# A change to a kernel

A Trainium2 kernel in Tile. Each change is traced through the code before it is run; then its result is given, and at the end why.

## The inputs

From the reference program:

~~~python
D_MODEL = 1024
BATCH = 1
SEQ = 512
DEPTH = 2
CTX_LEN = 256
GRID_W = 64
D_MIX = D_MODEL
D_S5 = D_MIX // 2
D_LRU = D_MIX - D_S5
S5_GROUP_CH = 16
S5_GROUPS = D_S5 // S5_GROUP_CH
S5_STATE = 64
LRU_HEADS = 8
LRU_HEAD_DIM = D_LRU // LRU_HEADS
LRU_CONV = 4
LRU_PAD = (2, 1)
LRU_C = 8.0
D_FF = 2816
FFN_CONV = 3
N_DIR = 2
N_MOD = 6
LN_EPS = 1e-6
DEEPNORM_ALPHA = (2 * DEPTH) ** 0.25
DEEPNORM_BETA = (8 * DEPTH) ** -0.25
kernel_name = "hybrid_s5_rglru_convffn_deepnorm_dit"
~~~

The reference program's inputs, by name, type and shape:

~~~text
x: float32 [1, 512, 1024]
c: float32 [1, 1024]
ctx: float32 [1, 256, 1024]
c_ctx: float32 [1024]
w_mod: float32 [2, 1024, 6144]
b_mod: float32 [2, 6144]
w_in: float32 [2, 1024, 1536]
s5_lam_re: float32 [2, 2, 32, 64]
s5_lam_im: float32 [2, 2, 32, 64]
s5_log_dt: float32 [2, 2, 32]
s5_b_re: float32 [2, 2, 32, 64, 16]
s5_b_im: float32 [2, 2, 32, 64, 16]
s5_c_re: float32 [2, 2, 32, 16, 64]
s5_c_im: float32 [2, 2, 32, 16, 64]
s5_d: float32 [2, 512]
s5_w_glu: float32 [2, 512, 512]
s5_b_glu: float32 [2, 512]
lru_conv_w: float32 [2, 4, 512]
lru_conv_b: float32 [2, 512]
lru_w_a: float32 [2, 2, 8, 64, 64]
lru_b_a: float32 [2, 2, 512]
lru_w_x: float32 [2, 2, 8, 64, 64]
lru_b_x: float32 [2, 2, 512]
lru_lam: float32 [2, 2, 512]
w_out: float32 [2, 1024, 1024]
ln1_g: float32 [2, 1024]
ln1_b: float32 [2, 1024]
ffn_w_up: float32 [2, 1024, 5632]
ffn_conv_w: float32 [2, 3, 3, 2816]
ffn_conv_b: float32 [2, 2816]
ffn_w_down: float32 [2, 2816, 1024]
ln2_g: float32 [2, 1024]
ln2_b: float32 [2, 1024]
~~~

## The kernel

This version passes the check below.

~~~python
import itertools
import math
from contextlib import ExitStack
import numpy as np
import concourse.bacc as _bacc
import concourse.bass as bass
import concourse.tile as tile
from concourse import mybir
from concourse._compat import with_exitstack
from concourse.bass_utils import run_bass_kernel_spmd
from concourse.masks import make_identity
F32 = mybir.dt.float32
F32R = mybir.dt.float32r
I32 = mybir.dt.int32
AF = mybir.ActivationFunctionType
ALU = mybir.AluOpType
MUL, ADD, SUB = ALU.mult, ALU.add, ALU.subtract
DEPTH = 2
D = 1024
KC = 8
LAT, CTX = 512, 256
NT = LAT + CTX
DFF = 2816
NCH = DFF // 128
EPS = 1e-6
ALPHA = (2 * DEPTH) ** 0.25
MAGIC = 12582912.0
LOG2E = 1.4426950408889634
LN2_HI = 0.693359375
LN2_LO = -2.12194440054690583e-4
PI2_1 = 6.28125
PI2_2 = float(np.float32(np.int64((2 * math.pi - 6.28125) * 2**21) / 2**21))
PI2_3 = float(np.float32(2 * math.pi - PI2_1 - PI2_2))
PI_LO = 3.1415925
@with_exitstack
def body(ctx: ExitStack, tc: tile.TileContext, a, out):
    nc = tc.nc
    V, S, G, PE = nc.vector, nc.scalar, nc.gpsimd, nc.tensor
    cp = ctx.enter_context(tc.tile_pool(name="cp", bufs=1))
    sb = ctx.enter_context(tc.tile_pool(name="sb", bufs=1))
    pp = ctx.enter_context(tc.tile_pool(name="pp", bufs=1, space=bass.MemoryType.PSUM))
    dp = ctx.enter_context(tc.tile_pool(name="dp", bufs=1, space=bass.MemoryType.DRAM))
    count = [0]
    where = [""]
    slots = {}
    def arena(pool, dt, **sizes):
        count[0] += 1
        t = pool.tile([128, 256 * sum(sizes.values())], dt, name=f"ar{count[0]}", tag="_".join(sizes))
        o = 0
        for n, kb in sizes.items():
            slots[n] = t, o, dt
            o += 256 * kb
    def several(prefix, n, kb):
        return {f"{prefix}{i}": kb for i in range(n)}
    arena(sb, F32R, **several("h", 16, 3))
    arena(sb, F32R, **several("w", 8, 4))
    arena(sb, F32, r0=4, r1=4, m0=4, m1=4, v0=4, v1=4, e=12, u=12, t0=3, t1=3, t2=3, gr=2, gs=2, f0=1)
    for n, like in (("v", "v0"), ("t", "t0"), ("f1", "t2")):
        slots[n] = slots[like]
    slots["f1"] = (slots["t2"][0], slots["t2"][1] + 512, F32)
    phases = ctx.enter_context(ExitStack())
    def phase(q, c, a_, b):
        phases.close()
        pool = phases.enter_context(tc.tile_pool(name="ph", bufs=1, reuse_waits="tile"))
        for dt, names, kb in ((q, [f"q{i}" for i in range(6)], 3), (c, ["c0", "c1"], 3), (a_, [f"a{i}" for i in range(4)], 4), (b, ["b"], 8)):
            for n in names:
                arena(pool, dt, **{n: kb})
    phase(F32, F32, F32, F32)
    banks_t = pp.tile([128, 8, 512], F32, name="banks", tag="banks")
    def carve(t, o, shape):
        n = int(np.prod(shape[1:]))
        v = t[0:shape[0], o:o + n]
        if len(shape) > 2:
            ax = " ".join(f"x{i}" for i in range(len(shape) - 1))
            v = v.rearrange(f"p ({ax}) -> p {ax}", **{f"x{i}": n for i, n in enumerate(shape[1:])})
        return v
    def new(slot, shape, dt=F32):
        t, o, has = slots[slot]
        assert has == dt, (slot, dt)
        return carve(t, o, shape)
    def const(name, shape, dt=F32):
        count[0] += 1
        return cp.tile(list(shape), dt, name=f"{name}_{count[0]}", tag=name)
    def psum(b, shape=(128, 512)):
        return carve(banks_t.rearrange("p b x -> p (b x)"), 512 * (6 if b == "pv" else int(b[1])), shape)
    def ring(*slots):
        it = itertools.cycle(slots)
        return lambda shape, dt=F32: new(next(it), shape, dt)
    def first_then(first, slots):
        it = itertools.chain(first, itertools.cycle(slots))
        return lambda shape, dt=F32: new(next(it), shape, dt)
    def banks(*slots):
        it = itertools.cycle(slots)
        def get():
            s = next(it)
            return psum(s) if isinstance(s, str) else s
        return get
    def dram(name, shape):
        return dp.tile(list(shape), F32, name=name, tag=name)
    def small(shape):
        count[0] += 1
        return cp.tile(list(shape), F32, name=f"{where[0]}_st_{count[0]}", tag="st", bufs=10)
    load = nc.sync.dma_start
    ident = const("ident", [128, 128])
    make_identity(nc, ident)
    mask = const("mask", [128, 16])
    for t in range(4):
        V.tensor_copy(mask[32 * t:32 * t + 32, :], ident[32 * t:32 * t + 32, 32 * t:32 * t + 16])
    halfpi = const("halfpi", [128, 1])
    V.memset(halfpi, math.pi / 2)
    mhalf = const("mhalf", [128, 1])
    V.memset(mhalf, -0.5)
    def split(src, hi, lo, lo_eng):
        S.activation(hi, src, AF.Copy)
        lo_eng.tensor_tensor(lo, src, hi.bitcast(F32), op=SUB)
    def mm3(ps, w, x, nk, first=True, last=True):
        for k in range(nk):
            wh, wl = w(k)
            xh, xl = x(k)
            PE.matmul(ps, wh, xh, start=first and k == 0, stop=False)
            PE.matmul(ps, wh, xl, start=False, stop=False)
            PE.matmul(ps, wl, xh, start=False, stop=last and k == nk - 1)
    raws = ring("r0", "r1")
    def halves(src, hi, lo, lo_eng=None):
        raw = raws(hi.shape)
        load(raw, src)
        split(raw, hi, lo, lo_eng or G)
        return hi, lo
    def wcols(slots, dram2d, col):
        sh = [128, KC, 128]
        return halves(dram2d[:, col:col + 128].rearrange("(k p) c -> p k c", p=128), slots(sh, F32R), slots(sh, F32R))
    class Stack:
        def __init__(self, t):
            self.t, self.p = t, 0
        def __call__(self, shape, dt=F32):
            n = int(np.prod(shape[1:]))
            v = carve(self.t, self.p, shape)
            self.p += n
            if dt != F32:
                v = v.bitcast(dt)
            return v
    def exp_acc(al, p, x, shape):
        mark = al.p
        xc, k, r, ki = al(shape), al(shape), al(shape), al(shape, I32)
        V.tensor_scalar(xc, x, -87.3, 88.72, op0=ALU.max, op1=ALU.min)
        V.tensor_scalar(k, xc, LOG2E, MAGIC, op0=MUL, op1=ADD)
        V.tensor_scalar(k, k, -MAGIC, None, op0=ADD)
        V.scalar_tensor_tensor(r, k, -LN2_HI, xc, op0=MUL, op1=ADD)
        V.scalar_tensor_tensor(r, k, -LN2_LO, r, op0=MUL, op1=ADD)
        V.tensor_scalar(p, r, 1 / 5040.0, None, op0=MUL)
        for c in (1 / 720.0, 1 / 120.0, 1 / 24.0, 1 / 6.0, 0.5, 1.0):
            V.scalar_tensor_tensor(p, p, c, r, op0=ADD, op1=MUL)
        V.tensor_scalar(ki, k, 127.0, 8388608.0, op0=ADD, op1=MUL)
        V.scalar_tensor_tensor(p, p, 1.0, ki.bitcast(F32), op0=ADD, op1=MUL)
        V.scalar_tensor_tensor(p, x, -87.3, p, op0=ALU.is_ge, op1=MUL)
        al.p = mark
        return p
    def reduce_angle(al, r, th, shape):
        mark = al.p
        k = al(shape)
        V.tensor_scalar(k, th, 1 / (2 * math.pi), MAGIC, op0=MUL, op1=ADD)
        V.tensor_scalar(k, k, -MAGIC, None, op0=ADD)
        V.scalar_tensor_tensor(r, k, -PI2_1, th, op0=MUL, op1=ADD)
        V.scalar_tensor_tensor(r, k, -PI2_2, r, op0=MUL, op1=ADD)
        V.scalar_tensor_tensor(r, k, -PI2_3, r, op0=MUL, op1=ADD)
        V.tensor_scalar(r, r, -PI_LO, PI_LO, op0=ALU.max, op1=ALU.min)
        al.p = mark
        return r
    def cos_sin(al, c, s, r, shape):
        mark = al.p
        ab = al(shape)
        V.scalar_tensor_tensor(ab, r, -1.0, r, op0=MUL, op1=ALU.max)
        S.activation(s, r, AF.Sin)
        S.activation(c, ab, AF.Sin, bias=halfpi, scale=-1.0)
        al.p = mark
    def cmul(o_re, o_im, a_re, a_im, b_re, b_im, t1, t2, e=None):
        e = e or V
        e.tensor_tensor(t1, a_re, b_re, op=MUL)
        e.tensor_tensor(t2, a_im, b_im, op=MUL)
        e.tensor_tensor(o_re, t1, t2, op=SUB)
        e.tensor_tensor(t1, a_re, b_im, op=MUL)
        e.tensor_tensor(t2, a_im, b_re, op=MUL)
        e.tensor_tensor(o_im, t1, t2, op=ADD)
    craw = new("t0", [16, 128])
    load(craw[0:8, :], a["c"].rearrange("o (k p) -> (o k) p", p=128))
    load(craw[8:16, :], a["c_ctx"].rearrange("(k p) -> k p", p=128))
    csig = new("t1", [16, 128])
    S.activation(csig, craw, AF.Sigmoid)
    V.tensor_mul(csig, csig, craw)
    cps = psum("p5", [128, 16])
    PE.transpose(cps, csig, ident[:16, :16])
    cond = const("cond", [128, KC, 32])
    V.memset(cond, 0.0)
    V.tensor_copy(cond[:, :, 0:2], cps.rearrange("p (v k) -> p k v", v=2))
    modc = [const(f"modc{l}", [128, 32, 2]) for l in range(DEPTH)]
    gd = [dram(f"gd{l}", [2, 2, D]) for l in range(DEPTH)]
    def row_of(l, q, row_ring):
        where[0] = f"mod{l}{q}"
        row = row_ring([128, 2, 256])
        bm = a["b_mod"][l, 2048 * q:2048 * q + 2048].rearrange("(h t j) -> t h j", h=2, t=4)
        for t in range(4):
            load(row[32 * t:32 * t + 32], bm[t].partition_broadcast(32))
        return row
    def mods(l, q, raw_ring, row_ring, bank):
        ps = bank().rearrange("p (h j) -> p h j", h=2)
        row = None if row_ring is raw_ring else row_of(l, q, row_ring)
        for h in range(2):
            for kc in range(KC):
                where[0] = f"mod{l}{q}"
                raw = raw_ring([128, 1024])
                load(raw, a["w_mod"][l, 128 * kc:128 * kc + 128, 2048 * q + 1024 * h:2048 * q + 1024 * h + 1024])
                for t in range(4):
                    PE.matmul(ps[32 * t:32 * t + 32, h, :], cond[:, kc, :], raw[:, 256 * t:256 * t + 256],
                              start=kc == 0, stop=kc == KC - 1, tile_position=(0, 32 * t))
                yield
        where[0] = f"mod{l}{q}"
        if row is None:
            row = row_of(l, q, row_ring)
        V.tensor_add(row, ps, row)
        if q > 0:
            for t in range(4):
                load(gd[l][q - 1, :, 256 * t:256 * t + 256], row[32 * t:32 * t + 2, q - 1, :])
        tp = bank().rearrange("p (i r) -> p i r", i=4)
        hs = {0: (0, 1), 1: (1,), 2: (0,)}[q]
        for h in hs:
            for j in range(2):
                PE.transpose(tp[:, 2 * h + j, :], row[:, h, 128 * j:128 * j + 128], ident)
        for h in hs:
            base = {0: 8 * h, 1: 16, 2: 24}[q]
            add = 1.0 if q == 2 or (q == 0 and h == 1) else 0.0
            for j in range(2):
                V.tensor_scalar(modc[l][:, base + j:base + 8:2, :],
                                tp[:, 2 * h + j, :].rearrange("p (t w) -> p t w", w=32)[:, :, 0:2], add, None, op0=ADD)
    def run(gen, n=99):
        for _ in range(n):
            if next(gen, 1):
                return
    def ln_scalars(src):
        st = small([128, 2, 6])
        V.bn_stats(st[:, 0, :], src[:, 0:512])
        V.bn_stats(st[:, 1, :], src[:, 512:1024])
        mv = small([128, 4])
        V.bn_aggr(mv[:, 0:2], st)
        V.tensor_scalar(mv[:, 2:3], mv[:, 1:2], EPS, None, op0=ADD)
        G.tensor_tensor(mv[:, 2:3], mv[:, 2:3], mhalf, op=ALU.pow)
        return mv[:, 0:1], mv[:, 2:3], mv[:, 3:4]
    def normalize(dst, src):
        mean, rstd, nmr = ln_scalars(src)
        G.tensor_scalar(nmr, mean, rstd, -1.0, op0=MUL, op1=MUL)
        S.activation(dst, src, AF.Identity, bias=nmr, scale=rstd)
    def new_features():
        return [[new(f"h{2 * k + i}", [128, NT], F32R) for i in range(2)] for k in range(KC)]
    def to_features(zs, t0, v, hT, shc, scc, l, bank, fulls):
        n = 128 * len(zs)
        cs = slice(128 * t0, 128 * t0 + n)
        nk = 512 // n
        for k0 in range(0, KC, nk):
            tp = bank()
            for k in range(k0, k0 + nk):
                for i, z in enumerate(zs):
                    o = n * (k - k0) + 128 * i
                    PE.transpose(tp[:, o:o + 128], z[:, 128 * k:128 * k + 128], ident)
            for k in range(k0, k0 + nk):
                src = tp[:, n * (k - k0):n * (k - k0) + n]
                sc, sh = modc[l][:, scc + k, v:v + 1], modc[l][:, shc + k, v:v + 1]
                hi, lo = (x[:, cs] for x in hT[k])
                full = fulls([128, n])
                S.activation(full, src, AF.Identity, bias=sh, scale=sc)
                S.activation(hi, full, AF.Copy)
                (G if k % 4 == 0 else V).tensor_tensor(lo, full, hi.bitcast(F32), op=SUB)
    def project(ps, w, hT, cs):
        mm3(ps, lambda k: (w[0][:, k, :], w[1][:, k, :]), lambda k: (hT[k][0][:, cs], hT[k][1][:, cs]), KC)
    LATS, CTXS = slice(0, LAT), slice(LAT, NT)
    def columns(l, bank):
        where[0] = f"cols{l}"
        al = Stack(new("b", [128, 2048]))
        rows = al([128, 3, 128])
        r0 = rows[:, 0, :]
        load(r0[0:4, :], a["s5_b_glu"][l].rearrange("(m p) -> m p", p=128))
        load(r0[4:20, :], a["lru_conv_w"][l].rearrange("k (m p) -> (k m) p", p=128))
        load(r0[20:24, :], a["lru_conv_b"][l].rearrange("(m p) -> m p", p=128))
        load(r0[24:32, :], a["lru_b_a"][l].rearrange("d (m p) -> (d m) p", p=128))
        load(r0[32:40, :], a["lru_b_x"][l].rearrange("d (m p) -> (d m) p", p=128))
        load(r0[40:48, :], a["lru_lam"][l].rearrange("d (m p) -> (d m) p", p=128))
        taps = a["ffn_conv_w"][l].rearrange("y x (c p) -> (y x c) p", p=128)
        load(rows[:, 1, :], taps[0:128, :])
        load(rows[0:70, 2, :], taps[128:198, :])
        load(rows[70:92, 2, :], a["ffn_conv_b"][l].rearrange("(c p) -> c p", p=128))
        tp = bank()[:, 0:268]
        PE.transpose(tp[:, 0:48], r0[0:48, :], ident[:48, :48])
        PE.transpose(tp[:, 48:176], rows[:, 1, :], ident)
        PE.transpose(tp[:, 176:268], rows[0:92, 2, :], ident[:92, :92])
        cols = const(f"cols{l}", [128, 268])
        V.tensor_copy(cols, tp)
        sh = [128, 8]
        lam = cols[:, 40:48]
        t = al(sh)
        V.scalar_tensor_tensor(t, lam, -1.0, lam, op0=MUL, op1=ALU.min)
        e = exp_acc(al, al(sh), t, sh)
        den = al(sh)
        V.tensor_scalar(den, e, 2.0, None, op0=ADD)
        V.reciprocal(den, den)
        z = al(sh)
        V.tensor_mul(z, e, den)
        z2 = al(sh)
        V.tensor_mul(z2, z, z)
        p = al(sh)
        V.tensor_scalar(p, z2, 1 / 17.0, None, op0=MUL)
        for c in (15, 13, 11, 9, 7, 5, 3):
            V.scalar_tensor_tensor(p, p, 1.0 / c, z2, op0=ADD, op1=MUL)
        V.scalar_tensor_tensor(p, p, 1.0, z, op0=ADD, op1=MUL)
        m = al(sh)
        V.tensor_scalar(m, lam, -1.0, 0.0, op0=MUL, op1=ALU.max)
        V.scalar_tensor_tensor(m, p, 2.0, m, op0=MUL, op1=ADD)
        coef = const(f"coef{l}", [128, 2, 8])
        V.tensor_scalar(coef[:, 0, :], m, -8.0, None, op0=MUL)
        V.tensor_scalar(coef[:, 1, :], m, 8.0, None, op0=MUL)
        return cols, coef
    csd = dram("csd", [DEPTH, 8, 128, 768])
    prm = {"r8": const("r8", [128, 32]), "tab": const("tab", [128, 4, 32, 8]), "bb": const("bb", [128, 2, 33, 16]),
           "cc": const("cc", [128, 2, 32, 16]), "dd": const("dd", [128, 8, 16])}
    def s5_params(l, bank, scratch, phase_slots, cs_slots, tmp_slot):
        where[0] = f"par{l}"
        sh = [128, 32]
        al = Stack(new(scratch, [128, 2048]))
        t = lambda: al(sh)
        lre, lim, wre, wim = t(), t(), t(), t()
        dt, are, th, mag, c1, s1, c8, s8 = (t() for _ in range(8))
        rr = dt
        t1, t2 = al([128, 32, 6]), al([128, 32, 6])
        base = al.p
        lraw = al([128, 2, 2, 64])[0:32]
        load(lraw[:, 0], a["s5_lam_re"][l].rearrange("d g p -> g d p"))
        load(lraw[:, 1], a["s5_lam_im"][l].rearrange("d g p -> g d p"))
        lps = bank()[:, 0:64].rearrange("p (i g) -> p i g", i=2)
        for i in range(2):
            PE.transpose(lps[:, i, :], lraw[:, i].rearrange("g d p -> g (d p)"), ident[:32, :32])
        V.tensor_copy(lre, lps[:, 0, :])
        V.tensor_copy(lim, lps[:, 1, :])
        ldt = t()
        for d in range(2):
            load(ldt[64 * d:64 * d + 64, :], a["s5_log_dt"][l, d].partition_broadcast(64))
        exp_acc(al, dt, ldt, sh)
        V.tensor_mul(are, lre, dt)
        V.tensor_mul(th, lim, dt)
        exp_acc(al, mag, are, sh)
        V.tensor_scalar(are, are, 8.0, None, op0=MUL)
        r8 = prm["r8"]
        exp_acc(al, r8, are, sh)
        reduce_angle(al, rr, th, sh)
        cos_sin(al, c1, s1, rr, sh)
        V.tensor_scalar(th, rr, 8.0, None, op0=MUL)
        reduce_angle(al, rr, th, sh)
        cos_sin(al, c8, s8, rr, sh)
        al.p = base
        pw = al([128, 2, 32, 9])
        V.memset(pw[:, 0, :, 0], 1.0)
        V.memset(pw[:, 1, :, 0], 0.0)
        V.tensor_mul(pw[:, 0, :, 1], mag, c1)
        V.tensor_mul(pw[:, 1, :, 1], mag, s1)
        def grow(tab, dst, src, n, mre, mim):
            b = lambda x: x.unsqueeze(2).to_broadcast([128, 32, n])
            cmul(tab[:, 0, :, dst:dst + n], tab[:, 1, :, dst:dst + n], tab[:, 0, :, src:src + n],
                 tab[:, 1, :, src:src + n], b(mre), b(mim), t1[:, :, :n], t2[:, :, :n])
        grow(pw, 2, 1, 1, pw[:, 0, :, 1], pw[:, 1, :, 1])
        grow(pw, 3, 1, 2, pw[:, 0, :, 2], pw[:, 1, :, 2])
        grow(pw, 5, 1, 4, pw[:, 0, :, 4], pw[:, 1, :, 4])
        tab = prm["tab"]
        for i in range(2):
            V.tensor_copy(tab[0:64, i], pw[0:64, i, :, 7::-1])
            V.tensor_copy(tab[64:128, i], pw[64:128, i, :, 0:8])
            V.tensor_copy(tab[0:64, 2 + i], pw[0:64, i, :, 1:9])
            V.tensor_copy(tab[64:128, 2 + i], pw[64:128, i, :, 8:0:-1])
        nr, den, q = t(), t(), t()
        V.tensor_scalar(nr, pw[:, 0, :, 1], -1.0, None, op0=ADD)
        ni = pw[:, 1, :, 1]
        V.tensor_mul(den, lre, lre)
        V.tensor_mul(q, lim, lim)
        V.tensor_add(den, den, q)
        V.reciprocal(den, den)
        V.tensor_mul(wre, nr, lre)
        V.tensor_mul(q, ni, lim)
        V.tensor_add(wre, wre, q)
        V.tensor_mul(wre, wre, den)
        V.tensor_mul(wim, ni, lre)
        V.tensor_mul(q, nr, lim)
        V.tensor_sub(wim, wim, q)
        V.tensor_mul(wim, wim, den)
        al.p = base
        bb = prm["bb"]
        V.memset(bb[:, :, 32, :], 0.0)
        for g0 in (0, 16):
            al.p = base
            gs = slice(g0, g0 + 16)
            braw = [al([128, 16, 16]) for _ in range(2)]
            for i, n in enumerate(("s5_b_re", "s5_b_im")):
                for d in range(2):
                    load(braw[i][64 * d:64 * d + 64], a[n][l, d, gs].rearrange("g p c -> p g c"))
            u1, u2 = al([128, 16, 16]), al([128, 16, 16])
            b = lambda x: x[:, gs].unsqueeze(2).to_broadcast([128, 16, 16])
            cmul(bb[:, 0, gs], bb[:, 1, gs], braw[0], braw[1], b(wre), b(wim), u1, u2)
        cc = prm["cc"]
        for i, n in enumerate(("s5_c_re", "s5_c_im")):
            al.p = base + 512 * i
            cw = al([128, 4, 2, 64])
            for d in range(2):
                load(cw[:, :, d, :], a[n][l, d].rearrange("(m g) c p -> (g c) m p", m=4))
            tp = bank().rearrange("p (m x) -> p m x", m=4)
            for m in range(4):
                PE.transpose(tp[:, m, :], cw[:, m].rearrange("q d p -> q (d p)"), ident)
            V.tensor_scalar(cc[:, i].rearrange("p (m g) c -> p m (g c)", m=4), tp, 1.0 if i == 0 else -1.0, None, op0=MUL)
        al.p = base
        hi, lo = (new(x, sh) if x else al(sh) for x, sh in zip(phase_slots, ([128, 2, 32, 12], [128, 2, 32, 8])))
        for x in (lo, hi):
            V.memset(x[:, 0, :, 0], 1.0)
            V.memset(x[:, 1, :, 0], 0.0)
        V.tensor_copy(lo[:, 0, :, 1], c8)
        V.tensor_copy(lo[:, 1, :, 1], s8)
        v1, v2 = t1[:, :, 0], t2[:, :, 0]
        def square(o, x):
            cmul(o[0], o[1], x[0], x[1], x[0], x[1], v1, v2)
            return o
        x, y = (c8, s8), (wre, wim)
        square(y, x)
        grow(lo, 2, 0, 2, *y)
        square(x, y)
        grow(lo, 4, 0, 4, *x)
        square(y, x)
        V.tensor_copy(hi[:, 0, :, 1], y[0])
        V.tensor_copy(hi[:, 1, :, 1], y[1])
        square(x, y)
        grow(hi, 2, 0, 2, *x)
        square(y, x)
        grow(hi, 4, 0, 4, *y)
        square(x, y)
        grow(hi, 8, 0, 4, *x)
        dd = prm["dd"]
        for q4 in range(4):
            load(dd[32 * q4:32 * q4 + 32],
                 a["s5_d"][l].rearrange("(h t c) -> t h c", t=4, c=16)[q4].partition_broadcast(32))
        V.tensor_mul(dd, dd, mask.unsqueeze(1).to_broadcast([128, 8, 16]))
        def rotations():
            for hb in range(8):
                gs = slice(4 * hb, 4 * hb + 4)
                cs = new(cs_slots[hb % 2], [128, 2, 4, 96])
                tt = new(tmp_slot, [128, 2, 4, 96])
                bh = lambda i: hi[:, i, gs].unsqueeze(3).to_broadcast([128, 4, 12, 8])
                bl = lambda i: lo[:, i, gs].unsqueeze(2).to_broadcast([128, 4, 12, 8])
                w = lambda x: x.rearrange("p g (a b) -> p g a b", b=8)
                for i, e, op in ((0, G, SUB), (1, V, ADD)):
                    e.tensor_tensor(w(cs[:, i]), bh(0), bl(i), op=MUL)
                    e.tensor_tensor(w(tt[:, i]), bh(1), bl(1 - i), op=MUL)
                    e.tensor_tensor(cs[:, i], cs[:, i], tt[:, i], op=op)
                load(csd[l, hb], cs.rearrange("p i g n -> p (i g n)"))
        return rotations
    td = dram("td", [DEPTH, 8, 128, 240])
    ud = dram("ud", [DEPTH, 4, 128, 8, 96])
    yd = dram("yd", [DEPTH, 4, 128, 8, 96])
    xsd = dram("xsd", [4, 128, D])
    class S5:
        def __init__(self, l, prm):
            self.l, self.prm = l, prm
            sc = new("b", [128, 2048])
            self.tv = sc[:, 0:512]
            self.tg = sc[:, 512:1024]
            self.tms = [sc[:, 1024 + 512 * i:1536 + 512 * i].rearrange("p (g x) -> p g x", g=4) for i in range(2)]
            vt = new("v", [128, 2048])
            self.vs = [vt[:, 768 * i:768 * i + 768].rearrange("p (i g n) -> p i g n", i=2, g=4) for i in range(2)]
            self.rt = vt[:, 1536:1920].rearrange("p (g n) -> p g n", g=4)
            uy = new("u", [128, 4, 768])
            self.U = [uy[:, i, :].rearrange("p (g n) -> p g n", g=8) for i in range(2)]
            self.Y = [uy[:, 2 + i, :].rearrange("p (g n) -> p g n", g=8) for i in range(2)]
            self.n0 = 32 if l == DEPTH - 1 else 0
        def load_u(self, m):
            where[0] = f"u{self.l}"
            for j in range(8):
                load(self.U[m % 2][16 * j:16 * j + 16], ud[self.l, m].rearrange("(g c) j n -> j c g n", c=16)[j])
        def store_y(self, m):
            n0 = self.n0
            for j in range(8):
                load(yd[self.l, m].rearrange("(g c) j n -> j c g n", c=16)[j][:, :, n0:96], self.Y[m % 2][16 * j:16 * j + 16, :, n0:96])
        def prep(self, hb):
            l, prm = self.l, self.prm
            where[0] = f"prep{l}"
            gs = slice(4 * hb, 4 * hb + 4)
            bc_j = lambda x: x.unsqueeze(3).to_broadcast([128, 4, 8, 16])
            bc_c = lambda x: x.unsqueeze(2).to_broadcast([128, 4, 8, 16])
            def outer(dst, ti, src, s0, e, tmp):
                pr, pi = bc_j(prm["tab"][:, ti, gs]), bc_j(prm["tab"][:, ti + 1, gs])
                xr, xi = bc_c(src[:, 0, gs]), bc_c(src[:, 1, gs])
                t1 = tmp.rearrange("p (g j c) -> p g j c", g=4, j=8)
                e.tensor_tensor(dst[:, 0], pr, xr, op=MUL)
                e.tensor_tensor(t1, pi, xi, op=MUL)
                e.tensor_tensor(dst[:, 0], dst[:, 0], t1, op=SUB if s0 else ADD)
                e.tensor_tensor(dst[:, 1], pr, xi, op=MUL)
                e.tensor_tensor(t1, pi, xr, op=MUL)
                e.tensor_tensor(dst[:, 1], dst[:, 1], t1, op=ADD if s0 else SUB)
            fo = new(f"a{2 + hb % 2}", [128, 2, 4, 8, 16])
            outer(fo, 2, prm["cc"], False, G, self.tg)
            fo2 = fo.rearrange("p i g j c -> p i g (j c)")
            ein = new("a0", [128, 2, 4, 8, 16])
            outer(ein, 0, prm["bb"], True, V, self.tv)
            et = new("a1", [128, 2, 4, 128])
            tp = psum("pv", [128, 2, 4, 128])
            for i in range(2):
                for g in range(4):
                    PE.transpose(tp[:, i, g, :], ein[:, i, g].rearrange("p j c -> p (j c)"), ident)
            S.activation(et, tp, AF.Copy)
            bb, cc = prm["bb"].rearrange("p i g c -> p i (g c)"), prm["cc"]
            gp = psum("pv", [128, 2, 512])
            for t in range(4):
                g = 4 * hb + t
                for b, o, n, rows, mv in ((0, 0, 112, slice(64, 128), lambda i: fo2[64:128, i, t, 16:128]),
                                          (0, 112, 16, slice(0, 128), lambda i: cc[:, i, g, :]),
                                          (1, 128, 112, slice(0, 64), lambda i: fo2[0:64, i, t, 0:112])):
                    for i in range(2):
                        PE.matmul(gp[32 * t:32 * t + 32, b, o:o + n], bb[rows, i, 16 * g:16 * g + 32], mv(i),
                                  start=i == 0, stop=i == 1, tile_position=(rows.start, 32 * t))
            gsb = new("gs", [128, 240])
            S.activation(gsb[:, 0:112], gp[:, 0, 0:112], AF.Copy)
            V.tensor_tensor(gsb[:, 112:128], gp[:, 0, 112:128], prm["dd"][:, hb, :], op=ADD)
            S.activation(gsb[:, 128:240], gp[:, 1, 128:240], AF.Copy)
            load(td[l, hb], gsb)
            tm = self.tms[hb % 2]
            for j in range(8):
                load(tm[16 * j:16 * j + 16],
                     td[l, hb].rearrange("(t c) w -> c t w", c=32)[0:16, :, 112 - 16 * j:240 - 16 * j])
            return et, fo2, tm
        def enter(self, hb, et):
            where[0] = f"s5{self.l}"
            gs = slice(4 * hb, 4 * hb + 4)
            h4 = slice(4 * (hb % 2), 4 * (hb % 2) + 4)
            U = self.U[hb // 2 % 2][:, h4]
            vp = psum("pv", [128, 2, 512])
            for i in range(2):
                for g in range(4):
                    PE.matmul(vp[:, i, 96 * g:96 * g + 96], et[:, i, g, :], U[:, g, :], start=True, stop=True)
            v, rt = self.vs[hb % 2], self.rt
            G.memset(v[:, :, :, 0:1], 0.0)
            vv = vp[:, :, 0:384].rearrange("p i (g n) -> p i g n", n=96)
            S.activation(v[0:64, :, :, 1:96], vv[0:64, :, :, 0:95], AF.Copy)
            S.activation(v[64:128, :, :, 1:33], vv[64:128, :, :, 31::-1], AF.Copy)
            S.activation(v[64:128, :, :, 33:96], vv[64:128, :, :, 95:32:-1], AF.Copy)
            S.activation(rt, self.prm["r8"][:, gs].unsqueeze(2).to_broadcast([128, 4, 96]), AF.Copy)
            G.memset(rt[:, :, 0:1], 0.0)
            cs = new("t0", [128, 2, 4, 96])
            load(cs.rearrange("p i g n -> p (i g n)"), csd[self.l, hb])
        def leave(self, hb, fo2, tm):
            h4 = slice(4 * (hb % 2), 4 * (hb % 2) + 4)
            U, Y = self.U[hb // 2 % 2][:, h4], self.Y[hb // 2 % 2][:, h4]
            v, rt, cs = self.vs[hb % 2], self.rt, new("t0", [128, 2, 4, 96])
            t = new("t1", [128, 2, 4, 96])
            u = new("t2", [128, 2, 4, 96])
            b = lambda i, s: cs[:, i:i + 1, :, s].to_broadcast([128, 2, 4, 96 - s.start])
            al = slice(0, 96)
            V.tensor_tensor(t, v, b(0, al), op=MUL)
            V.tensor_tensor(u, v[:, ::-1], b(1, al), op=MUL)
            V.tensor_tensor(t[:, 0], t[:, 0], u[:, 0], op=ADD)
            V.tensor_tensor(t[:, 1], t[:, 1], u[:, 1], op=SUB)
            for i in range(2):
                V.tensor_tensor_scan(v[:, i].rearrange("p g n -> p (g n)"), rt.rearrange("p g n -> p (g n)"),
                                     t[:, i].rearrange("p g n -> p (g n)"), 0.0, op0=MUL, op1=ADD)
            n0 = self.n0
            k = slice(n0, 96)
            V.tensor_tensor(t[:, :, :, k], v[:, :, :, k], b(0, k), op=MUL)
            V.tensor_tensor(u[:, :, :, k], v[:, ::-1, :, k], b(1, k), op=MUL)
            st = v
            for i, op in ((0, SUB), (1, ADD)):
                V.tensor_tensor(st[0:64, i, :, k], t[0:64, i, :, k], u[0:64, i, :, k], op=op)
                if n0 == 0:
                    V.tensor_tensor(st[64:128, i, :, 31::-1], t[64:128, i, :, 0:32], u[64:128, i, :, 0:32], op=op)
                V.tensor_tensor(st[64:128, i, :, 95:31:-1], t[64:128, i, :, 32:96], u[64:128, i, :, 32:96], op=op)
            yp = psum("p5")[:, 0:4 * (96 - n0)].rearrange("p (g n) -> p g n", g=4)
            for g in range(4):
                PE.matmul(yp[:, g, :], tm[:, g, :], U[:, g, k], start=True, stop=False)
                PE.matmul(yp[:, g, :], fo2[:, 0, g, :], st[:, 0, g, k], start=False, stop=False)
                PE.matmul(yp[:, g, :], fo2[:, 1, g, :], st[:, 1, g, k], start=False, stop=True)
            S.activation(Y[:, :, k], yp, AF.Copy)
    class LRU:
        def __init__(self, l, cols, coef, keep):
            self.l, self.cols, self.coef, self.keep = l, cols, coef, keep
            where[0] = f"wg{l}"
            self.raw = new("gr", [128, 2, 2, 128])
            G.memset(self.raw, 0.0)
            self.gates = ring(*(f"q{i}" for i in range(6)))
        def conv4(self, m, lat, ctxt):
            cw = lambda k: self.cols[:, 4 + 4 * k + m:5 + 4 * k + m]
            xc = new(f"c{m % 2}", [128, NT])
            for ps, o, n in ((ctxt, LAT, CTX), (lat, 0, LAT)):
                S.activation(xc[:, o:o + n], ps[:, 0:n], AF.Identity, bias=self.cols[:, 20 + m:21 + m], scale=cw(2))
                for k, dst, src in ((0, slice(o + 2, o + n), slice(0, n - 2)),
                                    (1, slice(o + 1, o + n), slice(0, n - 1)),
                                    (3, slice(o, o + n - 1), slice(1, n))):
                    V.scalar_tensor_tensor(xc[:, dst], ps[:, src], cw(k), xc[:, dst], op0=MUL, op1=ADD)
            return xc
        def weights(self, m):
            where[0] = f"wg{self.l}"
            w = new(f"w{4 + m % 2}", [128, 2, 2, 2, 128], F32R)
            raw = self.raw
            for i, n in enumerate(("lru_w_a", "lru_w_x")):
                for h in range(2):
                    load(raw[64 * h:64 * h + 64, :, i, 64 * h:64 * h + 64], a[n][self.l, :, 2 * m + h].rearrange("d i j -> i d j"))
            split(raw, w[:, 0], w[:, 1], G)
            return w
        def __call__(self, m, xc, bank):
            cols, coef, keep = self.cols, self.coef, self.keep
            w = self.weights(m)
            where[0] = f"lru{self.l}"
            xh, xl = new("w6", [128, NT], F32R), new("w7", [128, NT], F32R)
            split(xc, xh, xl, G)
            gates = []
            for d in range(2):
                for i in range(2):
                    s = self.gates([128, NT])
                    b = 24 + 8 * i + 4 * d + m
                    for o, n in ((LAT, CTX), (0, LAT)):
                        gp = bank()[:, 0:n]
                        mm3(gp, lambda k: (w[:, 0, d, i, :], w[:, 1, d, i, :]), lambda k: (xh[:, o:o + n], xl[:, o:o + n]), 1)
                        S.activation(s[:, o:o + n], gp, AF.Sigmoid, bias=cols[:, b:b + 1])
                    gates.append(s)
            hs = []
            for d in range(2):
                r = gates[2 * d]
                j = 4 * d + m
                th = self.gates([128, NT])
                S.activation(th, r, AF.Tanh, scale=coef[:, 1, j:j + 1])
                S.activation(r, r, AF.Exp, scale=coef[:, 0, j:j + 1])
                hs.append(th)
            for d in range(2):
                V.tensor_mul(gates[2 * d + 1], gates[2 * d + 1], xc)
            for d in range(2):
                V.tensor_mul(xc, gates[2 * d], gates[2 * d])
                V.scalar_tensor_tensor(hs[d], xc, 1.0, hs[d], op0=ADD, op1=MUL)
                S.activation(hs[d], hs[d], AF.Sqrt)
            for d in range(2):
                aa, i_, h = gates[2 * d], gates[2 * d + 1], hs[d]
                V.tensor_mul(i_, i_, h)
                if d == 0:
                    V.tensor_tensor_scan(h[:, LAT:NT], aa[:, LAT:NT], i_[:, LAT:NT], 0.0, op0=MUL, op1=ADD)
                    V.tensor_tensor_scan(h[:, 0:LAT], aa[:, 0:LAT], i_[:, 0:LAT], h[:, NT - 1:NT], op0=MUL, op1=ADD)
                else:
                    V.tensor_tensor_scan(h[:, ::-1], aa[:, ::-1], i_[:, ::-1], 0.0, op0=MUL, op1=ADD)
            G.tensor_tensor(hs[0][:, 0:keep], hs[0][:, 0:keep], hs[1][:, 0:keep], op=ADD)
            return hs[0]
    tmps = ring("gr", "gs")
    def residual(xs_t, ps, g, half, first):
        cs = slice(512 * half, 512 * half + 512)
        tmp = tmps([128, 512])
        V.tensor_tensor(tmp, ps, g[:, cs], op=MUL)
        if first:
            V.scalar_tensor_tensor(xs_t[:, cs], xs_t[:, cs], ALPHA, tmp, op0=MUL, op1=ADD)
        else:
            G.tensor_tensor(xs_t[:, cs], xs_t[:, cs], tmp, op=ADD)
    def post_norm(xs_t, lg, lb):
        mean, rstd, _ = ln_scalars(xs_t)
        V.scalar_tensor_tensor(xs_t, xs_t, mean, lg, op0=SUB, op1=MUL)
        V.scalar_tensor_tensor(xs_t, xs_t, rstd, lb, op0=MUL, op1=ADD)
    def bcast(t, src):
        load(t, src.partition_broadcast(128))
        return t
    def load_lgb(g, b):
        t = new("t", [128, 2, D])
        return bcast(t[:, 0], g), bcast(t[:, 1], b)
    def token_rows(t):
        return a["x"][0, 128 * t:128 * t + 128, :] if t < 4 else a["ctx"][0, 128 * (t - 4):128 * (t - 4) + 128, :]
    order0 = [4, 5, 0, 1, 2, 3]
    rotations = s5_params(0, banks("p5"), "t", ("c0", "c1"), ("q3", "q4"), "q5")
    where[0] = "x"
    xin = [new("e", [128, 3, D]), new("u", [128, 3, D])]
    zt = {}
    for i, t in enumerate(order0):
        x = xin[i // 3][:, i % 3, :]
        load(x, token_rows(t))
        normalize(x, x)
        zt[t] = x
    par = [columns(0, banks("p5"))]
    start = mods(0, 0, ring("m0", "m1", "a0", "a1", "a2", "a3", "v0", "v1", "r0", "r1"), ring("gs"), banks("p4"))
    run(start)
    where[0] = "feat"
    hT = new_features()
    fb, fl = banks("p0", "p1", "p2", "p3"), ring("q0", "q1", "q2")
    to_features([zt[t] for t in range(4)], 0, 0, hT, 0, 8, 0, fb, fl)
    to_features([zt[4], zt[5]], 4, 1, hT, 0, 8, 0, fb, fl)
    for l in range(DEPTH):
        last = l == DEPTH - 1
        nt = 4 if last else 6
        ntok = 128 * nt
        order = order0[6 - nt:]
        cols, coef = par[l]
        if l > 0:
            phase(F32, F32, F32, F32)
        wr = first_then(("w4", "w5"), ("w0", "w1", "w2", "w3"))
        lat_b, ctx_b = banks("p0", "p1"), banks("p2")
        gate_b, md_b = banks("p3"), banks("p4")
        s5 = S5(l, prm)
        md_r = ring("m0", "m1")
        filler = itertools.chain(mods(l, 1, md_r, md_r, md_b), mods(l, 2, md_r, md_r, md_b))
        def proj(col, tag, do_ctx=True, parts=False):
            where[0] = f"{tag}{l}"
            w = wcols(wr, a["w_in"][l], col)
            lat = lat_b()
            ctxt = ctx_b() if do_ctx else None
            if do_ctx and l > 0:
                project(ctxt[:, 0:CTX], w, hT, CTXS)
            if parts:
                project(lat[:, 0:256], w, hT, slice(0, 256))
                project(lat[:, 256:512], w, hT, slice(256, 512))
            else:
                project(lat, w, hT, LATS)
            if do_ctx and l == 0:
                project(ctxt[:, 0:CTX], w, hT, CTXS)
            return lat, ctxt
        def u_part(m):
            lat, ctxt = proj(128 * m, "u", parts=l > 0 and m < 2)
            ut = s5.Y[m % 2].rearrange("p g n -> p (g n)").rearrange("p (j n) -> p j n", j=8)
            S.activation(ut[:, :, 0:32].rearrange("p j n -> p n j"), ctxt[:, 0:CTX].rearrange("p (n j) -> p n j", j=8), AF.Copy)
            S.activation(ut[:, :, 32:96].rearrange("p j n -> p n j"), lat.rearrange("p (n j) -> p n j", j=8), AF.Copy)
            load(ud[l, m], ut)
        lru = LRU(l, cols, coef, ntok)
        ge = [None]
        def g_part(m):
            if m == 0:
                where[0] = f"g{l}"
                ge[0] = new("e", [128, 4, NT])
            lat, ctxt = proj(1024 + 128 * m, "g", do_ctx=not last)
            S.activation(ge[0][:, m, 0:LAT], lat, AF.Gelu_apprx_tanh)
            if not last:
                S.activation(ge[0][:, m, LAT:NT], ctxt[:, 0:CTX], AF.Gelu_apprx_tanh)
        xcs = {}
        def x_part(m):
            lat, ctxt = proj(512 + 128 * m, "x")
            xcs[m] = lru.conv4(m, lat, ctxt)
        def lru_part(m):
            h = lru(m, xcs[m], gate_b)
            V.tensor_mul(ge[0][:, m, 0:ntok], ge[0][:, m, 0:ntok], h[:, 0:ntok])
        fill = {0: [(x_part, 0), (g_part, 0)], 1: [(x_part, 1), (lru_part, 0)], 2: [(g_part, 1), (x_part, 2)],
                3: [(lru_part, 1), (g_part, 2)], 4: [(x_part, 3), (lru_part, 2)], 5: [(g_part, 3)], 6: [(lru_part, 3)], 7: []}
        ready = {0: s5.prep(0)}
        if l == 0:
            rotations()
        for m in range(4):
            u_part(m)
            if m < 2:
                s5.load_u(m)
        for hb in range(8):
            et, fo2, tm = ready[hb]
            s5.enter(hb, et)
            if hb < 7:
                ready[hb + 1] = s5.prep(hb + 1)
            s5.leave(hb, fo2, tm)
            if hb % 2:
                s5.store_y(hb // 2)
                if hb < 4:
                    s5.load_u(hb // 2 + 2)
            for f, m in fill[hb]:
                f(m)
            run(filler, 5)
        run(filler)
        where[0] = f"ylru{l}"
        ylru = [[new(f"h{2 * m + i}", [128, NT], F32R) for i in range(2)] for m in range(4)]
        for m in range(4):
            split(ge[0][:, m, 0:ntok], ylru[m][0][:, 0:ntok], ylru[m][1][:, 0:ntok], G)
        phase(F32R, F32R, F32R, F32R)
        where[0] = f"glu{l}"
        n0, nj = (32, 64) if last else (0, 96)
        y5 = [[new(f"h{8 + 2 * m + i}", [128, 8 * nj], F32R) for i in range(2)] for m in range(4)]
        yts = []
        for m in range(4):
            yt = new(("m0", "m1", "t1", "t2")[m], [128, 8, 96])[:, :, n0:96]
            load(yt, yd[l, m, :, :, n0:96])
            S.activation(yt, yt, AF.Gelu_apprx_tanh)
            yts.append(yt)
            hi, lo = (x.rearrange("p (j n) -> p j n", j=8) for x in y5[m])
            split(yt, hi, lo, V)
        wglu = [halves(a["s5_w_glu"][l, 256 * k:256 * k + 256, :].rearrange("(k p) n -> p k n", p=128),
                       new(f"a{2 * k}", [128, 2, 512], F32R), new(f"a{2 * k + 1}", [128, 2, 512], F32R)) for k in range(2)]
        ys5 = []
        glu_b = banks("p3", "p4")
        n = 4 * nj
        for m in range(4):
            sg = new("t0", [128, 8, nj])
            for h2 in range(2):
                ps = glu_b()[:, 0:n]
                mm3(ps, lambda k: [wglu[k // 2][i][:, k % 2, 128 * m:128 * m + 128] for i in range(2)],
                    lambda k: [y5[k][i][:, n * h2:n * h2 + n] for i in range(2)], 4)
                S.activation(sg[:, 4 * h2:4 * h2 + 4].rearrange("p j n -> p (j n)"), ps, AF.Sigmoid, bias=cols[:, m:m + 1])
            V.tensor_tensor(sg, sg, yts[m], op=MUL)
            ys5.append([new(s, [128, NT], F32R) for s in (("q0", "q1"), ("q2", "q3"), ("q4", "q5"), ("c0", "c1"))[m]])
            for o, sl in ((0, slice(32 - n0, 96 - n0)),) + (() if last else ((LAT, slice(0, 32)),)):
                nn = 64 if o == 0 else 32
                hi, lo = (x[:, o:o + 8 * nn].rearrange("p (n j) -> p j n", j=8) for x in ys5[m])
                split(sg[:, :, sl], hi, lo, V)
        where[0] = f"out{l}"
        gt = new("v", [128, 2, D])
        g1 = [bcast(gt[:, v], gd[l][0, v]) for v in range(1 if last else 2)]
        xin = [new("e", [128, 3, D]), new("u", [128, 3, D])]
        xs = {}
        for i, t in enumerate(order):
            xs[t] = xin[i // 3][:, i % 3, :]
            load(xs[t], xsd[t] if l > 0 else token_rows(t))
        out_b = banks("p0", "p1", "p2")
        def out_weights(k0, k, hi, lo):
            r = 512 * k0 + 128 * k
            return halves(a["w_out"][l, r:r + 128, :], hi, lo)
        def out_tile(t, y, ws, first):
            for half in range(2):
                ps = out_b()
                cs = slice(512 * half, 512 * half + 512)
                ks = (0, 1, 2, 3) if first else (1, 2, 3, 0)
                mm3(ps, lambda k: [y[ks[k]][i][:, 128 * t:128 * t + 128] for i in range(2)],
                    lambda k: [ws[ks[k]][i][:, cs] for i in range(2)], 4)
                residual(xs[t], ps, g1[t // 4], half, first)
        ws = [out_weights(1, k, new(f"w{2 * k}", [128, D], F32R), new(f"w{2 * k + 1}", [128, D], F32R)) for k in range(4)]
        for t in order:
            out_tile(t, ylru, ws, True)
        wb = new("b", [128, 2, D], F32R)
        ws = [None] * 4
        for k, hl in ((1, ("a0", "a1")), (2, ("a2", "a3")), (3, None), (0, ("w0", "w1"))):
            ws[k] = out_weights(0, k, *([new(x, [128, D], F32R) for x in hl] if hl else (wb[:, 0], wb[:, 1])))
        lg, lb = load_lgb(a["ln1_g"][l], a["ln1_b"][l])
        zr = ring("m0", "m1")
        pvt = psum("pv", [128, 2, 512])
        fb, fl = banks("p5", pvt[:, 0], pvt[:, 1]), ring("f0", "f1")
        h2T = new_features()
        def finish(t, zs, hT, shc, scc, ll):
            z = zr([128, D])
            normalize(z, xs[t])
            zs.append(z)
            if len(zs) == 2:
                to_features(zs, t - 1, t // 4, hT, shc, scc, ll, fb, fl)
                zs.clear()
        zs = []
        for t in order:
            where[0] = f"out{l}"
            out_tile(t, ys5, ws, False)
            post_norm(xs[t], lg, lb)
            finish(t, zs, h2T, 16, 24, l)
        phase(F32R, F32, F32R, F32)
        where[0] = f"ffn{l}"
        gt = new("v", [128, 2, D])
        g2 = [bcast(gt[:, v], gd[l][1, v]) for v in range(1 if last else 2)]
        tap = lambda y, x, ch: cols[:, 48 + (3 * y + x) * NCH + ch:49 + (3 * y + x) * NCH + ch]
        rng = {-1: (slice(1, None), slice(0, -1)), 0: (slice(None), slice(None)), 1: (slice(0, -1), slice(1, None))}
        wr = ring(*(f"w{i}" for i in range(8)))
        up_b, ctx_b = banks("p0", "p1", "p2", "p3"), banks("p4")
        pvt = psum("pv", [128, 2, 512])
        down_b = banks("p5", pvt[:, 0])
        accs = ring("t2", "c0", "c1")
        acts = ring(*(f"q{i}" for i in range(6)))
        wds = ring("a0", "a1", "a2", "a3")
        def chunk_up(ch):
            where[0] = f"up{l}"
            ws = [wcols(wr, a["ffn_w_up"][l], o + 128 * ch) for o in (0, DFF)]
            lat = [up_b(), up_b()]
            ctxt = None if last else ctx_b().rearrange("p (i n) -> p i n", i=2)
            def do_ctx():
                for i in range(2):
                    if not last:
                        project(ctxt[:, i, :], ws[i], h2T, CTXS)
            if ch < 2:
                if ch == 0:
                    do_ctx()
                for c0 in (0, 256):
                    for i in range(2):
                        project(lat[i][:, c0:c0 + 256], ws[i], h2T, slice(c0, c0 + 256))
                if ch == 1:
                    do_ctx()
            else:
                for i in range(2):
                    project(lat[i], ws[i], h2T, LATS)
                do_ctx()
            return lat, ctxt
        def chunk_act(ch, lat, ctxt, slots):
            acc = accs([128, NT])
            S.activation(acc[:, 0:LAT], lat[0], AF.Identity, scale=tap(1, 1, ch))
            av = acc[:, 0:LAT].rearrange("p (y x) -> p y x", x=64)
            uv = lat[0].rearrange("p (y x) -> p y x", x=64)
            for dy, dx in ((0, -1), (0, 1), (-1, 0), (1, 0), (-1, -1), (-1, 1), (1, -1), (1, 1)):
                (yo, yi), (xo, xi) = rng[dy], rng[dx]
                V.scalar_tensor_tensor(av[:, yo, xo], uv[:, yi, xi], tap(1 + dy, 1 + dx, ch), av[:, yo, xo], op0=MUL, op1=ADD)
            if not last:
                S.activation(acc[:, LAT:NT], ctxt[:, 0, :], AF.Identity, scale=tap(1, 1, ch))
                for dx in (-1, 1):
                    xo, xi = rng[dx]
                    V.scalar_tensor_tensor(acc[:, LAT:NT][:, xo], ctxt[:, 0, xi], tap(1, 1 + dx, ch), acc[:, LAT:NT][:, xo], op0=MUL, op1=ADD)
            cb = cols[:, 48 + 198 + ch:49 + 198 + ch]
            S.activation(acc[:, 0:ntok], acc[:, 0:ntok], AF.Gelu_apprx_tanh, bias=cb)
            V.tensor_tensor(acc[:, 0:LAT], acc[:, 0:LAT], lat[1], op=MUL)
            if not last:
                V.tensor_tensor(acc[:, LAT:NT], acc[:, LAT:NT], ctxt[:, 1, :], op=MUL)
            act = [slots([128, NT], F32R) for _ in range(2)]
            split(acc[:, 0:ntok], act[0][:, 0:ntok], act[1][:, 0:ntok], V)
            return act
        def down_weights(gi, half, wds):
            where[0] = f"wd{l}"
            src = a["ffn_w_down"][l, 256 * gi:256 * gi + 256, 512 * half:512 * half + 512]
            return halves(src.rearrange("(k p) c -> p k c", p=128), wds([128, 2, 512], F32R), wds([128, 2, 512], F32R))
        def down(act, wd, t, half, first):
            where[0] = f"down{l}"
            ps = down_b()
            mm3(ps, lambda k: [act[k][i][:, 128 * t:128 * t + 128] for i in range(2)],
                lambda k: [wd[k // 2][i][:, k % 2, :] for i in range(2)], len(act))
            residual(xs[t], ps, g2[t // 4], half, first)
        def down_all(gi, act):
            for half in range(2):
                wd = [down_weights(gi, half, wds)]
                for t in order:
                    down(act, wd, t, half, gi == 0)
                    yield
        md_r = ring("m0", "m1")
        md_b = banks(pvt[:, 1])
        nxt = iter(()) if last else mods(l + 1, 0, md_r, md_r, md_b)
        pending, act = None, []
        for ch in range(NCH):
            up = chunk_up(ch)
            if pending is not None:
                run(pending, nt)
            if ch == NCH - 1:
                acts = ring("w6", "w7")
            act.append(chunk_act(ch, *up, acts))
            if ch >= 10:
                run(nxt, 2)
            if not last and ch == 3:
                par.append(columns(l + 1, md_b))
                s5_params(l + 1, md_b, "b", (None, None), ("t0", "t0"), "t1")()
            if ch % 2 and ch < NCH - 4:
                pending, act = down_all(ch // 2, act), []
        run(nxt)
        n = NCH // 2
        wlast = ring("w0", "w1", "w2", "w3")
        wd = list(zip(*([down_weights(gi, half, slots) for half in range(2)] for gi, slots in ((n - 2, wds), (n - 1, wlast)))))
        lg, lb = load_lgb(a["ln2_g"][l], a["ln2_b"][l])
        if not last:
            fb = banks(pvt[:, 1], "p4")
            zr = ring("m0", "m1")
            hT = new_features()
        zs = []
        for t in order:
            for half in range(2):
                down(act, wd[half], t, half, False)
            where[0] = f"ln2{l}"
            post_norm(xs[t], lg, lb)
            if last:
                load(out[0, 128 * t:128 * t + 128, :], xs[t])
                continue
            if t < 4:
                load(xsd[t], xs[t])
            finish(t, zs, hT, 0, 8, l + 1)
def kernel(**inputs):
    nc = _bacc.Bacc("TRN2", target_bir_lowering=False, num_devices=1)
    arrays, aps = {}, {}
    for name, value in inputs.items():
        value = np.ascontiguousarray(value)
        arrays[f"in_{name}_dram"] = value
        aps[name] = nc.dram_tensor(f"in_{name}_dram", value.shape, mybir.dt.from_np(value.dtype), kind="ExternalInput").ap()
    out = nc.dram_tensor("out_0_dram", (1, LAT, D), F32, kind="ExternalOutput").ap()
    with tile.TileContext(nc, schedule_with_timeline_sim=True) as tc:
        body(tc, aps, out)
    res = run_bass_kernel_spmd(nc, [arrays], core_ids=[0])
    return res.results[0]["out_0_dram"]
~~~

## The check

Each version is built for the chip and then run in the instruction-level simulator with its race detector on. The run must end, and the outputs must be finite and agree with the reference within bounds. A version can fail by a data race, a semaphore race, a deadlock, NaN or inf, wrong values, a read of memory that it has not written, or a refusal by the build. The simulator fills memory that was never written with NaN and refuses most reads of bytes that still belong to an earlier tile. Tile gives a tile its slot at its first write; tiles of one tag take their slots in the order in which the code first writes them, while other ready work may be reordered; a deadlock over slots is found when the kernel is built.

## Change 1, to the kernel above

~~~diff
--- before.py
+++ after.py
@@ -501,25 +501,25 @@
             ein = new("a0", [128, 2, 4, 8, 16])
             outer(ein, 0, prm["bb"], True, V, self.tv)
             et = new("a1", [128, 2, 4, 128])
-            tp = psum("pv", [128, 2, 4, 128])
+            tp = psum("p3", [128, 4, 128])
             for i in range(2):
                 for g in range(4):
-                    PE.transpose(tp[:, i, g, :], ein[:, i, g].rearrange("p j c -> p (j c)"), ident)
-            S.activation(et, tp, AF.Copy)
+                    PE.transpose(tp[:, g, :], ein[:, i, g].rearrange("p j c -> p (j c)"), ident)
+                S.activation(et[:, i], tp, AF.Copy)
             bb, cc = prm["bb"].rearrange("p i g c -> p i (g c)"), prm["cc"]
-            gp = psum("pv", [128, 2, 512])
+            gps = psum("p3"), psum("pv", [128, 2, 512])[:, 1, 384:496]
             for t in range(4):
                 g = 4 * hb + t
-                for b, o, n, rows, mv in ((0, 0, 112, slice(64, 128), lambda i: fo2[64:128, i, t, 16:128]),
-                                          (0, 112, 16, slice(0, 128), lambda i: cc[:, i, g, :]),
-                                          (1, 128, 112, slice(0, 64), lambda i: fo2[0:64, i, t, 0:112])):
+                for gp, o, n, rows, mv in ((gps[0], 0, 112, slice(64, 128), lambda i: fo2[64:128, i, t, 16:128]),
+                                           (gps[0], 112, 16, slice(0, 128), lambda i: cc[:, i, g, :]),
+                                           (gps[1], 0, 112, slice(0, 64), lambda i: fo2[0:64, i, t, 0:112])):
                     for i in range(2):
-                        PE.matmul(gp[32 * t:32 * t + 32, b, o:o + n], bb[rows, i, 16 * g:16 * g + 32], mv(i),
+                        PE.matmul(gp[32 * t:32 * t + 32, o:o + n], bb[rows, i, 16 * g:16 * g + 32], mv(i),
                                   start=i == 0, stop=i == 1, tile_position=(rows.start, 32 * t))
             gsb = new("gs", [128, 240])
-            S.activation(gsb[:, 0:112], gp[:, 0, 0:112], AF.Copy)
-            V.tensor_tensor(gsb[:, 112:128], gp[:, 0, 112:128], prm["dd"][:, hb, :], op=ADD)
-            S.activation(gsb[:, 128:240], gp[:, 1, 128:240], AF.Copy)
+            S.activation(gsb[:, 0:112], gps[0][:, 0:112], AF.Copy)
+            V.tensor_tensor(gsb[:, 112:128], gps[0][:, 112:128], prm["dd"][:, hb, :], op=ADD)
+            S.activation(gsb[:, 128:240], gps[1], AF.Copy)
             load(td[l, hb], gsb)
             tm = self.tms[hb % 2]
             for j in range(8):
@@ -690,8 +690,8 @@
         if l > 0:
             phase(F32, F32, F32, F32)
         wr = first_then(("w4", "w5"), ("w0", "w1", "w2", "w3"))
-        lat_b, ctx_b = banks("p0", "p1"), banks("p2")
-        gate_b, md_b = banks("p3"), banks("p4")
+        lat_b = ctx_b = gate_b = banks("p0", "p1", "p2")
+        md_b = banks("p4")
         s5 = S5(l, prm)
         md_r = ring("m0", "m1")
         filler = itertools.chain(mods(l, 1, md_r, md_r, md_b), mods(l, 2, md_r, md_r, md_b))
~~~

### Trace

1. The diff in order.
- `tp` in `prep`: was banks 6 and 7, shape [128,2,4,128]; now bank 3, shape [128,4,128], filled once per `i` and copied once per `i` into `et[:, i]`.
- `gp`: was `psum("pv")`, banks 6 and 7. Now `gps[0]` is all of bank 3, and `gps[1]` is bank 7, columns 384:496.
- Tuple loop: the bank index is replaced by a view, and the third group's offset changes from 128 to 0.
- `gsb` copies: they read the new views.
- Rings: `lat_b`, `ctx_b` and `gate_b` become one ring over p0, p1, p2; `md_b` stays p4.

2. Shapes. `psum("p3")` carves columns 1536:2048 of the flattened bank tile, giving [128,512]. With [128,4,128] it is the same 512 words, exactly one 2 KiB bank. `et` is [128,2,4,128], so `et[:, i]` is [128,4,128] and matches `tp`. `psum("pv", [128, 2, 512])[:, 1, 384:496]` is [128,112] starting at flattened word 7·512+384 = 3968. The destination `gsb[:, 128:240]` is 112 wide. `gps[0][:, 112:128]` is 16 wide and matches `prm["dd"][:, hb, :]`. The vector add has one PSUM input and one SBUF input, which is legal. No output crosses a bank.

3. Does the single-bank `tp` lose data? For i=0, four transposes write columns 0:512, then `S.activation(et[:, i], tp, AF.Copy)` reads them. For i=1 the same columns are overwritten. That is a write after a read across engines, on the same bytes of the one tile `banks_t`, so a tracked dependency makes PE wait for the ACT copy. After i=1's copy, the `gps[0]` matmuls write the same bank and wait likewise. All of `et` is written before `enter` uses it; both halves have their own copy inside the `i` loop.

4. Are all bytes of `gps` written before being read? For t=0..3 the output rows are 32t:32t+32, M=32 from `bb[rows, i, 16 * g:16 * g + 32]`, covering 128 partitions. For the last block, hb=7 and t=3, g=31, so columns 496:528 are used; `bb` has 33·16 = 528 and group 32 is memset. Columns 0:112 and 112:128 of bank 3, and 384:496 of bank 7, are each covered. The reads are exactly those ranges.

5. Accumulation bits in bank 3. Group A (columns 0:112) runs i=0 with start and then i=1; group B (112:128) follows with start on the same quadrant. B's start clears A's bits, but A is complete and its data stays. The danger would be B landing between A's two matmuls: A's i=1 needs `fo2[:, 1]`, which GpSimd writes later than `fo2[:, 0]`, while B needs only `cc`. These matmuls share one bank of one tile, and Tile tracks PSUM by bank, with TensorE pairs kept in queue order. The old A and B shared bank 6 in the same arrangement, with the same early-ready B, so no new demand arises here.

6. Bank 7 is shared with `vp`. `enter` writes `vp[:, i, 96 * g:96 * g + 96]`, columns 0:384, each with start and stop in one matmul. Does a `gps[1]` matmul corrupt it? Its start clears bits over bank 7 × quadrant and leaves data alone, as the Trainium skill's PSUM page says. Columns 384:496 are disjoint from 0:384, so the `vp` values survive.
The converse: could the `vp` of `enter(hb+1)` fall between i=0 and i=1 of a `gps[1]` group from `prep(hb+1)`? Program order is `enter(0)`, `prep(1)`, `leave(0)`, `enter(1)`, `prep(2)`. By the bank-level ordering of step 5, `enter(1)` follows all of `prep(1)`'s bank 7 matmuls. Disjoint columns alone would not give this; the bank-level tracking does.

7. Engine collisions on bank 7. `S.activation(v[0:64, ...], vv...)` reads columns 0:384 of bank 7 while PE may be ready to write columns 384:496 for `prep(hb+1)`. On the chip this would be a collision even with disjoint columns. Both are views of `banks_t`, one tensor, and Tile serializes different engines on the same bank within a tensor. The ACT read of `gps[1]` against the next `vp` write closes the same way. In bank 3, the ACT read of 0:112 and the vector read of 112:128 are also serialized; bank 6 had the same pair before.

8. Row tiles. The PSUM page warns that writes from different row tiles into one bank can collide. Bank 3 receives rows 64..127 matmuls (`tile_position` 64) and full 128-row matmuls and transposes; a full one overlaps those array rows and is not a separate concurrent tile. Rows 0..63 matmuls go only to bank 7, where the other writers, `vp` and the full-height `mods` of the FFN stage, use all rows. So the 0 and 64 row tiles never target one bank.

9. The merged ring. First trips at l=0: `u_part(0)` takes lat=p0, ctxt=p1; `u_part(1)` takes p2, p0; `u_part(2)` takes p1, p2; `u_part(3)` takes p0, p1. Each is read by its two ACT copies before the next `proj`. In hb=0, `x_part(0)` takes p2, p0 and `conv4` consumes both inside the call; only SBUF `xc` is kept in `xcs`. `g_part(0)` takes p1, p2 and reads them at once. Middle: `lru_part(0)` draws eight banks singly, each `mm3` followed immediately by its Sigmoid. At l=1, `g_part` has `do_ctx` false and takes one bank, which shifts phase harmlessly. A call to `proj` holds at most two views out of three banks, so lat and ctxt never coincide.

10. Is anything held across yields in these banks? `mods` keeps `ps` open over 16 yields, but in p4 through `md_b`, outside the new ring and outside bank 3. `yp` uses p5. The row bank p3 is now used in this stage only by `prep`; before it, `to_features` uses p0..p3, and afterwards `glu_b` uses p3, all in tracked program order. At the layer boundary `up_b` has finished with p3, in program order, before `prep(0)` of layer 1.

11. Slots and deadlock. No pool, tag or `bufs` changes, and PSUM remains one tile. The new waits all point backwards in program order: transpose i=1 on copy i=0, `gps[0]` on copy i=1, projections on earlier consumers. No cycle is formed. SBUF size is unchanged.

12. Weighing. No place leads to a fault. The riskiest access is the accumulating `gps[1]` in bank 7 beside `vp`. It closes by the columns (`0:384` against `384:496`), complete one-matmul `vp` groups, and bank-level ordering within `banks_t`. The forecast is that the version should pass; the remaining doubt is the ordering of same-bank TensorE groups.

Verdict before the run: it passes the check (chance of passing: 92 in 100).

### Result

The version passed the check.

## Why change 1 passed

A near version failed with a data race:

~~~text
PsumBankConflict: PSUM bank conflict (core 0): PE WRITE(banks_85) and the earlier PE WRITE(banks_85) both use PSUM bank 3, partitions 0-31, and nothing orders them: the earlier instruction is PE instruction #276 and engine PE is only synchronized with PE instructions through #269. PSUM collision: two Tensor Engine matmuls from different row tiles (stationary operands at SBUF partitions 64 and 0, tiling mode 64x32) write the same PSUM bank quadrant (partitions 0-31 and 0-31) without ordering. The PE array runs different row tiles of one tiling mode concurrently; on trn2 this is NRT error 1004 (PSUM_COLLISION) at 4 or more fp32 columns per matmul and silently wrong sums at 1-2 columns.
[cut]
~~~

From that version to this one:

~~~diff
--- before.py
+++ after.py
@@ -508,16 +508,17 @@
                 S.activation(et[:, i], tp, AF.Copy)
             bb, cc = prm["bb"].rearrange("p i g c -> p i (g c)"), prm["cc"]
-            gp = psum("p3")
+            gps = psum("p3"), psum("pv", [128, 2, 512])[:, 1, 384:496]
             for t in range(4):
                 g = 4 * hb + t
-                for o, n, rows, mv in ((0, 112, slice(64, 128), lambda i: fo2[64:128, i, t, 16:128]),
-                                       (112, 16, slice(0, 128), lambda i: cc[:, i, g, :]),
-                                       (128, 112, slice(0, 64), lambda i: fo2[0:64, i, t, 0:112])):
+                for gp, o, n, rows, mv in ((gps[0], 0, 112, slice(64, 128), lambda i: fo2[64:128, i, t, 16:128]),
+                                           (gps[0], 112, 16, slice(0, 128), lambda i: cc[:, i, g, :]),
+                                           (gps[1], 0, 112, slice(0, 64), lambda i: fo2[0:64, i, t, 0:112])):
                     for i in range(2):
                         PE.matmul(gp[32 * t:32 * t + 32, o:o + n], bb[rows, i, 16 * g:16 * g + 32], mv(i),
                                   start=i == 0, stop=i == 1, tile_position=(rows.start, 32 * t))
             gsb = new("gs", [128, 240])
-            S.activation(gsb, gp[:, 0:240], AF.Copy)
-            V.tensor_tensor(gsb[:, 112:128], gsb[:, 112:128], prm["dd"][:, hb, :], op=ADD)
+            S.activation(gsb[:, 0:112], gps[0][:, 0:112], AF.Copy)
+            V.tensor_tensor(gsb[:, 112:128], gps[0][:, 112:128], prm["dd"][:, hb, :], op=ADD)
+            S.activation(gsb[:, 128:240], gps[1], AF.Copy)
             load(td[l, hb], gsb)
             tm = self.tms[hb % 2]
~~~

The likeliest break was two row tiles writing one PSUM bank. In `prep`, the first group reads `bb` and `fo2` at partitions 64:128, the third at 0:64, and both write `gp[32 * t:32 * t + 32, ...]`. The near version put both in `gp = psum("p3")`. Its message names bank 3, partitions 0-31, stationary operands at 64 and 0, mode 64x32. Partitions 0-31 mean t=0.

Here `gps = psum("p3"), psum("pv", [128, 2, 512])[:, 1, 384:496]` sends the 64-row group to bank 3 and the 0-row group to bank 7. The kernel before the change had the same protection through the index `b`: banks 6 and 7. The other bank 3 writers in this stage, the `cc` matmuls and the transposes, use all 128 rows. In bank 7, `vp` uses all 128 rows and columns 0:384, beside 384:496.

Disjoint columns did not save the near version (0:112 against 128:240), since the rule goes by bank and quadrant. The message gives that rule. The Trainium skill's PSUM page states it too, and the Tile notes add that two TensorE instructions get queue order only, which is not enough across row tiles. Chip behaviour is not run.

The trace in hindsight. The forecast was right. Step 8 decided it: 64-row matmuls go to bank 3, 0-row matmuls to bank 7. Step 12 instead ranked `gps[1]` beside `vp` as riskiest; the near run shows the row-tile split was the closer edge.

One false detail in step 8: it gives bank 7's other writers as "`vp` and the full-height `mods` of the FFN stage, use all rows". `columns(l + 1, md_b)` and `s5_params(l + 1, md_b, ...)` also write bank 7 there, some of their transposes over only 48, 92 or 32 rows. The list also leaves out the `to_features` transposes, which reach bank 7 through `pvt[:, 1]` and use all 128 rows. All of them start at partition 0, so no matmul with stationary operands at partition 64 enters bank 7 and the conclusion stands.

In step 6 the bank-level tracking puts `enter(1)` behind the bank 7 matmuls of `prep(1)`. Between two TensorE instructions it gives queue order only; it serializes pairs of different engines.

The result shows that no same-bank TensorE group gave a wrong value or a race in this build in the simulator; it does not show that Tile orders such groups beyond the queue.

To carry over. When tiled matmuls are packed into fewer PSUM banks, list each one's start row in SBUF and its bank and quadrant. Disjoint columns do not separate different row tiles in one bank.
